# A change to a kernel

A Trainium2 kernel in Tile. Each change is traced through the code before it is run; then its result is given, and at the end why.

## The inputs

From the reference program:

~~~python
D_MODEL = 1024
BATCH = 1
SEQ = 256
DEPTH = 2
D_MIX = D_MODEL
SB_HEAD_DIM = 64
SB_HEADS = (D_MIX // 2) // SB_HEAD_DIM
SB_WIDTH = SB_HEADS * SB_HEAD_DIM
SB_BLOCK = 128
GLA_HEADS = 4
GLA_DV = (D_MIX // 2) // GLA_HEADS
GLA_DK = GLA_DV // 2
GLA_K_WIDTH = GLA_HEADS * GLA_DK
GLA_V_WIDTH = GLA_HEADS * GLA_DV
GLA_RANK = 16
GLA_GATE_NORM = 16.0
GLA_CHUNK = 64
D_IN_PROJ = 3 * SB_WIDTH + 2 * GLA_K_WIDTH + 2 * GLA_V_WIDTH + GLA_RANK
N_GROUPS = 4
EXPERTS_PER_GROUP = 8
TOP_K_IN_GROUP = 2
D_EXPERT = 256
N_MOD = 6
EPS = 1e-6
GRID_W = 64
ROPE_THETA = 10000.0
NEG_INF = -1e30
Q_BLOCK = 128
MLA_HEADS = 4
MLA_Q_RANK = 192
MLA_KV_RANK = 128
MLA_NOPE_DIM = 64
MLA_ROPE_DIM = 32
MLA_V_DIM = 64
DIFF_HEADS = 4
DIFF_QK_DIM = 32
DIFF_V_DIM = 64
SWA_Q_HEADS = 4
SWA_KV_HEADS = 2
SWA_GROUP = SWA_Q_HEADS // SWA_KV_HEADS
SWA_HEAD_DIM = 64
WINDOW = 128
SWA_BLOCK = 128
NA_HEADS = 4
NA_HEAD_DIM = 64
NA_ROWS_MAX = 8
NA_COLS = 16
D_FF = 4 * D_MODEL
def setup_inputs(seed=0):
    out = dict(first_inputs(seed))
    for name, value in second_inputs(seed + 1).items():
        if name != "x":
            out[name + "_2"] = value
    return out
def setup_inputs(seed=0):
    import zlib
    import numpy as np
    out = dict(_drawn_inputs(seed))
    spreads = {}
    factors = {'norm_mix': 2.989,
     'b_gk': 2.969,
     'q_gain': 8.0,
     'k_gain': 5.098,
     'gla_gain': 5.491,
     'b_router_grp': 24.198,
     'b_router_exp': 17.467,
     'mla_q_norm_g_2': 13.916,
     'diff_lambda_k1_2': 2.923,
     'diff_lambda_q2_2': 4.029,
     'diff_lambda_k2_2': 8.0,
     'diff_subln_g_2': 8.728,
     'swa_sinks_2': 8.0,
     'norm_ffn': 5.751,
     'mla_kv_norm_g_2': 3.412,
     'na_rpb_2': 4.207,
     'out_g_mla_2': 6.679,
     'out_g_swa_2': 5.666,
     'out_g_na_2': 6.193,
     'norm2_g_2': 3.384}
    for name, (base, spread) in spreads.items():
        noise = np.random.default_rng([zlib.crc32(name.encode()), seed]).standard_normal(out[name].shape)
        drawn = base * np.exp(spread * noise) if base else spread * noise
        out[name] = __import__('jax').numpy.asarray(drawn.astype(out[name].dtype))
    for name, factor in factors.items():
        out[name] = (out[name] * factor).astype(out[name].dtype)
    return out
~~~

## The kernel

This version passes the check below. Parts that the changes do not touch are left out, as marked.

~~~python
import itertools
import math
from contextlib import ExitStack
import numpy as np
import concourse.bass as bass
from concourse import mybir
F32 = mybir.dt.float32
F32R = mybir.dt.float32r
I32 = mybir.dt.int32
AF = mybir.ActivationFunctionType
ALU = mybir.AluOpType
AX = mybir.AxisListType
PSUM = bass.MemoryType.PSUM
P = 128
S = 256
D = 1024
KT = D // P
# ... lines 18 to 24 stand in the diff
CST = {}
def _cst_layout():
    col = 0
    for name, n in (
        ("ident", 128), ("tri16", 128), ("strict", 128), ("ones", 128), ("iota", 32), ("desc4", 4), ("desc8", 8),
# ... lines 30 to 32 left out
        ("rows", 128),
    ):
        CST[name] = (col, n)
# ... lines 36 to 38 left out
CST_1, CST_2 = CST["end"][0], CST["end2"][0]
SM = {}
def _sm_layout():
    col = 0
    for name, n in (
        ("nm", 8), ("nf", 8), ("qg", 1), ("kg", 1), ("gg", 1), ("rb", 36), ("n1", 8), ("n2", 8),
# ... lines 45 to 51 left out
class Kern:
# ... lines 53 to 56 left out
        self.wp = pool("wp", NSTREAM)
        self.n = 0
        self.pin = False
# ... lines 60 to 65 left out
    def ps(self, tag="tr"):
        return self.pp.tile([P, 512], F32, tag="p_" + tag, name=self.name("p_" + tag), bufs=self.nb[tag])
    def pd(self):
        return self.ps("d")
    def tl(self, pool, shape, tag, dt=F32, bufs=None):
        kw = {} if bufs is None else {"bufs": bufs}
        return pool.tile(shape, dt, tag=tag, name=self.name(tag), **kw)
    def c(self, name):
        a, n = CST[name]
        if a >= CST_1:
            return self.cst2[:, a - CST_1 : a - CST_1 + n]
        return self.cst[:, a : a + n]
    def s(self, l, name, i=None, n=1):
        a, w = SM[name]
        a += l * N_SM
        if i is None:
            return self.sm[:, a : a + w]
        return self.sm[:, a + i : a + i + n]
    def mm(self, out, lhsT, rhs, start, stop, skip=False):
        self.keep(self.nc.tensor.matmul(out, lhsT, rhs, start=start, stop=stop, skip_group_check=skip))
    def tr(self, out, in_, n=P):
# ... lines 87 to 90 left out
    def all(self, gen):
        for _ in gen:
            pass
        return self.got
    def plan(self, items):
        self.items, self.sent, self.ready, self.held = items, 0, [], {}
        self.free = [self.wp] * NSTREAM
    def more(self, pool):
        self.wx = pool
        self.free += [pool] * NMORE
    def pump(self):
        while self.sent < len(self.items) and self.free:
            src, shape, last = self.items[self.sent]
# ... lines 104 to 117 left out
    def next(self):
        self.pump()
        w, pool = self.ready.pop(0)
        self.held[id(w)] = (w, pool)
        return w
# ... lines 123 to 125 left out
    def rstd(self, ss, n, div, pool, rows=P):
# ... lines 127 to 131 left out
        nc.scalar.activation(y, y, AF.Exp, scale=-0.5)
# ... lines 133 to 138 left out
    def x_sq(self, t, h, pool, bufs=None):
        junk = self.tl(pool, [P, 512], "b2", bufs=bufs)
        self.nc.scalar.activation(junk, self.x[:, t, h * 512 : (h + 1) * 512], AF.Square, accum_out=self.xss[:, t, h : h + 1])
    def x_rstd(self, pool):
        sm = self.tl(pool, [P, 2], "x_sm")
        self.nc.vector.tensor_tensor(sm, self.xss[:, :, 0], self.xss[:, :, 1], op=ALU.add)
        return self.rstd(sm, 2, D, pool)
# ... lines 146 to 172 left out
    def dense_feat(self, w, act, tag="d"):
# ... lines 174 to 176 left out
        for half in range(2):
            o = self.ps(tag)
            for f in range(2):
                c0 = (half * 2 + f) * P
# ... lines 181 to 195 left out
        self.nc.vector.tensor_tensor(lo, src, hi.bitcast(F32), op=ALU.subtract)
    def hilo_ps(self, hi, lo, ps, gain=None):
# ... lines 198 to 206 left out
    def setup(self):
# ... lines 208 to 211 left out
        self.cst = self.tl(self.cp, [P, CST_1], "cst")
# ... lines 213 to 222 left out
        nc.scalar.activation(e, cc, AF.Exp, scale=-1.0)
        nc.vector.tensor_scalar(e, e, 1.0, None, op0=ALU.add)
# ... lines 225 to 227 left out
        nc.vector.tensor_copy(self.crep, e[:, :].unsqueeze(2).to_broadcast([P, KT, 32]))
        self.xss = self.tl(self.cp, [P, 2, 2], "xss")
        self.mod = [self.tl(self.cp, [P, 48], f"mod{l}") for l in range(2)]
        self.gf = self.tl(self.fp, [P, D], "gf")
# ... lines 232 to 234 left out
    def small(self, l, queue):
# ... lines 236 to 239 left out
        queue.dma_start(self.gk, d["gk"][l])
        self.rw = self.tl(self.fp, [P, KT, 36], "rw")
        queue.dma_start(self.rw, d["rw"][l])
    def ada(self, l, b, pool, tag="o", tag2="tr"):
        nc = self.nc
        nt = 4 if b < 2 else 2
        ps = self.ps(tag)
        rows = self.tl(pool, [P, 512], "brow", bufs=1)
        nc.scalar.dma_start(rows, self.d["brow"][l, b])
        for j in range(nt):
            w = self.next()
            for kk in range(2):
                for g in range(4):
                    if nt == 4:
                        k, rhs = 2 * j + kk, w[:, kk, g * 512 : (g + 1) * 512]
                    else:
                        i = 2 * kk + g % 2
# ... lines 257 to 266 stand in the diff
            for j in range(4):
                o, u = pt[:, j * n : (j + 1) * n], rows[:, j * P : (j + 1) * P]
                if n == 4:
                    self.mm(o, u, pick, True, True, True)
                else:
                    self.mm(o, u, pick[:, 0::2], True, False, True)
                    self.mm(o, u, pick[:, 1::2], False, True, True)
            nc.vector.tensor_copy(
                self.mod[l][:, b * 16 : b * 16 + 4 * n].rearrange("p (g j) -> p j g", j=4),
# ... lines 276 to 291 stand in the diff
    def mod_cols(self, l, shift, scale, gain, pool):
        nc = self.nc
        A = self.tl(pool, [P, KT], "modA")
        nc.vector.scalar_tensor_tensor(A, self.mod[l][:, scale * 8 : scale * 8 + 8], 1.0, gain, op0=ALU.add, op1=ALU.mult)
        return A, self.mod[l][:, shift * 8 : shift * 8 + 8]
    def xn(self, pool, xn=None):
        r = self.x_rstd(pool)
        parts = []
        for i in range(4):
            cs = slice(i * S, (i + 1) * S)
            u = xn[:, :, cs] if xn is not None else self.tl(pool, [P, 2, S], "b2x", bufs=4)
            self.nc.vector.tensor_scalar(u[:, 0, :], self.x[:, 0, cs], r[:, 0:1], None, op0=ALU.mult)
            self.nc.scalar.activation(u[:, 1, :], self.x[:, 1, cs], AF.Copy, scale=r[:, 1:2])
            parts.append(u)
        return parts
    def transposed(self, src, k0, tag="tr"):
        ps = self.ps(tag)
        for i in range(2):
            for t in range(2):
                self.tr(ps[:, i * S + t * P : i * S + (t + 1) * P], src[:, t, (k0 + i) * P : (k0 + i + 1) * P])
        return ps
    def modulated(self, xn, A, B, pool, act=None, f32=None, xT=None):
        nc = self.nc
        for k2 in range(KT // 2):
            ps = xT[k2] if xT else self.transposed(xn[k2], 0)
            for i in range(2):
                k = 2 * k2 + i
                src, a, b = ps[:, i * S : (i + 1) * S], A[:, k : k + 1], B[:, k : k + 1]
                if f32 is not None and k % 2:
                    nc.vector.tensor_scalar(f32[:, k, :], src, a, b, op0=ALU.mult, op1=ALU.add)
                elif f32 is not None:
                    nc.scalar.activation(f32[:, k, :], src, AF.Identity, scale=a, bias=b)
                else:
                    t = self.tl(pool, [P, S], "b2")
                    nc.scalar.activation(t, src, AF.Identity, scale=a, bias=b)
                    nc.vector.tensor_copy(act[0][:, k, :], t)
                    nc.vector.tensor_tensor(act[1][:, k, :], t, act[0][:, k, :].bitcast(F32), op=ALU.subtract)
    def logsig(self, y, shape, pool, tag):
        nc = self.nc
        a = self.tl(pool, shape, tag + "a", bufs=1)
        nc.scalar.activation(a, y, AF.Abs)
        nc.scalar.activation(a, a, AF.Exp, scale=-1.0)
# ... lines 334 to 337 left out
    def mixer1(self, l):
        nc, tc = self.nc, self.tc
        with ExitStack() as es:
            self.pin = True
# ... lines 342 to 344 left out
            o1 = es.enter_context(tc.tile_pool(name=f"o1{l}", bufs=1))
            self.banks(es, d=2, z=3, o=1, tr=2)
            if l == 0:
                for t in range(2):
                    for h in range(2):
                        self.x_sq(t, h, wk)
                u = self.tl(wk, [P, 2, 512], "b4", bufs=1)[:, 0, 0:384]
                nc.sync.dma_start(u, self.d["cst"][:, CST_2 : CST_2 + 384])
# ... lines 353 to 367 stand in the diff
                for k in range(KT):
                    self.products(o, w, act, [k], 0, KT - 1, 512)
                    if k < KT - 1:
                        yield
                self.done(w)
                self.got = o
                yield
# ... lines 375 to 394 stand in the diff
                for i in range(2):
                    ps = self.transposed(qn, 2 * i)
                    for pr in range(2):
# ... lines 398 to 404 stand in the diff
                w = self.next()
                o = self.dense_feat(w, act, "z")
                self.done(w)
                gqk = self.tl(gp, [P, 4, S], "gqk")
                for i in range(2):
                    nc.scalar.copy(gqk[:, 2 * i : 2 * i + 2, :], o[i].rearrange("p (a b) -> p a b", b=S))
                lrT = self.low_rank(act, wk)
                g = self.gla(l, gqk, gv, lrT, wk, gp, o1)
                steps(ada, 1)
                next(g)
                q = tok()
# ... lines 416 to 423 stand in the diff
                next(g)
                steps(k, 3)
# ... lines 426 to 437 stand in the diff
            for t in range(2):
                nc.scalar.copy(v[:, t, :], self.got[t])
            ms = [None] * 4
            act_of = lambda i: lambda k, ts: (ms[k][:, i, ts] if k < 4 else mg[i][:, k, ts])
            mix = [act_of(0), act_of(1)]
            ws, y = [], []
            def out(h, ks):
                if len(ws) == h:
                    ws.append(self.next())
                    y.append([self.ps("dz"[h]), self.ps("dz"[h])])
                for k in ks:
                    self.products(y[h], ws[h], mix, [k], 0, 3, 512)
                    yield
            def gate():
                yield from tok()
                gr = self.tl(kp, [P, 2, 512], "gr")
                for t in range(2):
                    ls = self.logsig(self.got[t], [P, 512], wk, "ls")
# ... lines 456 to 461 stand in the diff
                self.gla_out(l, self.on, mg)
                yield from out(0, (4, 5, 6, 7, 2))
            mg = None
            fill = gate()
            head = self.stick(l, qkT, v, ms, wk, kp)
            for n in STICK:
                next(head, None)
                for _ in range(n):
                    next(fill)
            for _ in head:
# ... lines 472 to 482 stand in the diff
                    u = self.tl(wk, [P, 512], "b2")
# ... lines 484 to 489 stand in the diff
        z_, sp_, w_, o_ = {}, {}, {}, {}
        def scores(h):
            hs = slice(64 * (h % 2), 64 * (h % 2) + 64)
            z = z_[h] = self.ps("z")
            q, k = qkT[h // 2][hs, 0, :], qkT[h // 2][hs, 1, :]
# ... lines 495 to 500 left out
            nc.scalar.activation(a, a, AF.Exp, scale=-1.0)
            nc.scalar.activation(a, a, AF.Ln, bias=1.0)
            sp = a
            nc.vector.scalar_tensor_tensor(sp, z[:, :384], 0.0, a, op0=ALU.max, op1=ALU.add)
# ... lines 505 to 509 left out
        def sums(h):
            z = z_[h]
            sh, sl = sp_.pop(h)
            for part in (sh, sl):
                self.mm(z[:, 0:S], self.ntri, part[:, 0:S], False, False, True)
                self.mm(z[:, P:S], self.nones, part[:, S:384], False, False, True)
                self.mm(z[:, S:384], self.ntri, part[:, S:384], False, part is sl, True)
            w = w_[h] = self.tl(kp, [P, 384], "s_a", bufs=3)
            nc.scalar.activation(w, z[:, :384], AF.Exp)
        def values(h):
            hs = slice(64 * (h % 2), 64 * (h % 2) + 64)
            w = w_.pop(h)
            if h % 2 == 0:
                o_[0] = self.ps("o")
            o = o_[0]
            self.mm(o[hs, 0:S], v[:, 0, h * 64 : h * 64 + 64], w[:, 0:S], True, False, True)
            self.mm(o[hs, P:S], v[:, 1, h * 64 : h * 64 + 64], w[:, S:384], False, True, True)
            if h % 2:
                m = self.tl(wk, [P, 2, S], "b2x", F32R, bufs=4)
                self.hilo_ps(m[:, 0, :], m[:, 1, :], o[:, :S])
                ms[h // 2] = m
# ... lines 531 to 541 stand in the diff
        for i, (kk, a) in enumerate((kk, a) for kk in range(2) for a in act):
            for g in range(4):
                k = 2 * g + kk
                self.mm(po[32 * g : 32 * g + 32, :S], self.lw[:, k, :], a[:, k, :].bitcast(F32), i == 0, i == 3)
# ... lines 546 to 548 left out
    def gla(self, l, gqk, gv, lrT, wk, gp, o1):
# ... lines 550 to 553 left out
        lg = self.logsig(y, [P, 512], wk, "ls")
        yield
        b = self.ps()
        for f in range(2):
            for t in range(2):
                self.mm(b[:, f * S + t * P : f * S + (t + 1) * P], lg[:, t * S + f * P : t * S + (f + 1) * P],
# ... lines 560 to 562 left out
        bl = self.tl(o1, [P, 8], "g_bl")
# ... lines 564 to 566 left out
        nc.vector.tensor_tensor(kd.rearrange("p (n c) -> p n c", c=64), bl.unsqueeze(2).to_broadcast([P, 8, 64]), b3,
# ... lines 568 to 574 left out
        nc.scalar.activation(enb, b, AF.Exp, scale=-1.0)
# ... lines 576 to 586 left out
        for par in range(2):
            p = self.ps("z")
            for f in range(2):
                for t in range(2):
                    ts = slice(t * P, (t + 1) * P)
                    hs = slice(64 * par, 64 * par + 64)
# ... lines 593 to 609 left out
        for n, src in ((1, kv[1][:, 0:S]), (2, kv[0][:, S:512])):
# ... lines 611 to 615 left out
        for par in range(2):
            for f in range(2):
                h = 2 * f + par
                hs = slice(64 * par, 64 * par + 64)
                for t in range(2):
                    cs = slice((f * 2 + t) * P, (f * 2 + t + 1) * P)
                    self.mm(op[par][:, cs], sc[:, par, f * 2 + t, :], gv[:, t, h * P : (h + 1) * P], True, False, True)
                    for half in range(2):
                        n = 2 * t + half
                        if n:
                            self.mm(op[par][64 * half : 64 * half + 64, cs], qd[hs, f, n * 64 : n * 64 + 64],
                                    st[hs, n - 1, f, :], False, n in (1, 3), True)
        on = self.tl(o1, [P, 2, 512], "g_on")
        ss = self.tl(o1, [P, 8], "g_ss")
        for par in range(2):
            sq = self.tl(wk, [P, 512], "b2")
            nc.scalar.activation(sq, op[par], AF.Square)
            nc.vector.tensor_reduce(ss[:, par * 4 : par * 4 + 4], sq.rearrange("p (a b) -> p a b", b=P), axis=AX.X, op=ALU.add)
            nc.scalar.copy(on[:, par, :], op[par])
        self.on, self.r_on = on, self.rstd(ss, 8, P, o1)
        yield
    def gla_gated(self, l, on, r, gr):
        nc = self.nc
        for par in range(2):
            u = on[:, par, :].rearrange("p (a b) -> p a b", b=P)
            nc.vector.tensor_tensor(u, u, r[:, par * 4 : par * 4 + 4].unsqueeze(2).to_broadcast([P, 4, P]), op=ALU.mult)
# ... lines 642 to 645 left out
    def gla_out(self, l, on, mix):
        for f in range(2):
            ps = self.ps()
            for par in range(2):
                for t in range(2):
                    self.tr(ps[:, par * S + t * P : par * S + (t + 1) * P], on[:, par, (2 * f + t) * P : (2 * f + t + 1) * P])
# ... lines 652 to 743 stand in the diff
            nc.vector.tensor_reduce(cnt, pr[:, 64:96], axis=AX.X, op=ALU.max)
            cnti = self.tl(big, [1, 1], "cnti", I32)
            nc.vector.tensor_copy(cnti, cnt[0:1, :])
            over = self.tl(big, [P, 2, 32], "over")
# ... lines 748 to 753 stand in the diff
                xg = self.tl(wk, [P, KT, P], "xg")
                qs = slice(q * P, (q + 1) * P)
                for k4 in range(2):
                    ps = self.ps("d")
                    for i in range(4):
                        ks = slice((4 * k4 + i) * P, (4 * k4 + i + 1) * P)
                        for t in range(2):
                            self.mm(ps[:, i * P : (i + 1) * P], xn[:, t, ks], pm[:, t, qs], t == 0, t == 1)
                    for i in range(4):
                        k = 4 * k4 + i
                        src = ps[:, i * P : (i + 1) * P]
                        if i % 2:
                            nc.scalar.activation(xg[:, k, :], src, AF.Identity, scale=A[:, k : k + 1], bias=B[:, k : k + 1])
                        else:
                            nc.vector.tensor_scalar(xg[:, k, :], src, A[:, k : k + 1], B[:, k : k + 1], op0=ALU.mult, op1=ALU.add)
                return xg
            def weights(q):
                pc = self.tl(wk, [P, 2, P], "pc")
                for t in range(2):
                    nc.gpsimd.tensor_tensor(pc[:, t, :].rearrange("p (e r) -> p e r", r=CAP),
                                            pm[:, t, q * P : (q + 1) * P].rearrange("p (e r) -> p e r", r=CAP),
                                            comb[:, t, 4 * q : 4 * q + 4].unsqueeze(2).to_broadcast([P, 4, CAP]), op=ALU.mult)
                ps = self.ps("d")
                for t in range(2):
                    self.tr(ps[:, t * P : (t + 1) * P], pc[:, t, :])
                pct = self.tl(wk, [P, S], "pct")
                nc.vector.tensor_copy(pct, ps[:, :S])
# ... lines 781 to 786 stand in the diff
                    w = self.next()
                    for kk in range(2):
                        k = 2 * j + kk
                        for e in range(4):
                            self.mm(pg[32 * e : 32 * e + 32, :], xg[:, k, 32 * e : 32 * e + 32], w[:, e, kk, :],
# ... lines 792 to 797 left out
                nc.scalar.activation(sg, pg[:, 0:256], AF.Silu)
# ... lines 799 to 801 left out
                nc.vector.tensor_tensor(hh, sg, pg[:, 256:512], op=ALU.mult)
                pt = self.ps("d")
                for f in range(2):
                    self.tr(pt[:, f * P : (f + 1) * P], hh[:, f * P : (f + 1) * P])
# ... lines 806 to 808 left out
                for f in range(2):
                    w = self.next()
# ... lines 811 to 815 left out
                ys = self.tl(wk, [P, D], "e_y")
                for h in range(2):
                    hs = slice(h * 512, (h + 1) * 512)
                    nc.vector.tensor_tensor(ys[:, hs], pd[h], gf[:, hs], op=ALU.mult)
                for h in range(2):
                    for t in range(2):
                        self.mm(y[t * 2 + h], pct[:, t * P : (t + 1) * P], ys[:, h * 512 : (h + 1) * 512], q == 0, q == 7)
                if q == 3:
# ... lines 824 to 837 stand in the diff
            for t in range(2):
                nc.vector.tensor_copy(ov[:, t, :], over[:, t, bass.ds(q * 4, 4)])
            for e in range(4):
                es = slice(e * 1024, (e + 1) * 1024)
                for t in range(2):
                    pg = self.ps("g")
                    for j in range(4):
                        w = self.tl(big, [P, 2, 512], "o_w")
                        nc.sync.dma_start(w, wm[l, bass.ds(q, 1), j, :, es].rearrange("a p (k n) -> p (a k) n", n=512))
                        for kk in range(2):
                            k = 2 * j + kk
                            self.mm(pg, hT[:, k, t * P : (t + 1) * P], w[:, kk, :], k == 0, k == KT - 1)
                    sg = self.tl(wk, [P, 256], "e_s")
                    nc.scalar.activation(sg, pg[:, 0:256], AF.Silu)
                    hh = self.tl(wk, [P, 256], "e_h")
                    nc.vector.scalar_tensor_tensor(hh, sg, ov[:, t, e : e + 1], pg[:, 256:512], op0=ALU.mult, op1=ALU.mult)
                    pt = self.ps("d")
                    for f in range(2):
                        self.tr(pt[:, f * P : (f + 1) * P], hh[:, f * P : (f + 1) * P])
                    ht = self.tl(wk, [P, 2, P], "e_t")
                    nc.vector.tensor_copy(ht, pt[:, :S].rearrange("p (f b) -> p f b", b=P))
                    pd = [self.ps("d"), self.ps("d")]
                    for f in range(2):
                        w = self.tl(big, [P, 2, 512], "o_w")
                        nc.sync.dma_start(w, wm[l, bass.ds(q, 1), 4 + f, :, es].rearrange("a p (k n) -> p (a k) n", n=512))
                        for h in range(2):
                            self.mm(pd[h], ht[:, f, :], w[:, h, :], f == 0, f == 1)
                    for h in range(2):
                        hs = slice(h * 512, (h + 1) * 512)
                        u = self.tl(wk, [P, 512], "e_u")
                        nc.vector.tensor_tensor(u, pd[h], gf[:, hs], op=ALU.mult)
                        nc.vector.tensor_tensor(self.x[:, t, hs], self.x[:, t, hs], u, op=ALU.add)
# ... lines 870 to 872 left out
        for k2 in range(KT // 2):
# ... lines 874 to 887 left out
        nc.vector.tensor_tensor(dst, src, cos.unsqueeze(1).to_broadcast([P, heads, dim]), op=ALU.mult)
        nc.vector.tensor_tensor(dst, dst, u, op=ALU.add)
    def softmax(self, src, scale, nm, sm, wk, sink=None):
# ... lines 891 to 904 left out
        ps = self.ps("sc")
# ... lines 906 to 910 left out
        ps = self.ps()
# ... lines 912 to 928 left out
        ps = self.transposed(on, 0)
        for i in range(2):
            self.hilo_ps(mix[0][:, 2 * m + i, :], mix[1][:, 2 * m + i, :], ps[:, i * S : (i + 1) * S], gains[i])
    def mixer_out(self, ov, sm, wk):
# ... lines 933 to 935 left out
        on = self.tl(wk, [P, 2, S], "on")
# ... lines 937 to 939 left out
        sq = self.tl(wk, [P, 512], "b2", bufs=3)
# ... lines 941 to 946 left out
    def mixer2(self, l):
        nc, tc, d = self.nc, self.tc, self.d
        with ExitStack() as es:
# ... lines 950 to 953 left out
            o1 = es.enter_context(tc.tile_pool(name=f"oq{l}", bufs=1))
# ... lines 955 to 974 left out
            A = self.tl(o1, [P, 2, 352], "mA")
# ... lines 976 to 992 left out
            pa, pb = self.ps("tr"), self.ps("ov")
# ... lines 994 to 1003 left out
            qk = self.tl(o1, [P, 2, 8, 96], "tin")
# ... lines 1005 to 1010 left out
                pk = self.ps(("tr", "ov")[t])
# ... lines 1012 to 1029 left out
            for j in (0, 2, 1, 3):
                ps = self.ps(("tr", "sc", "ov", "sc")[j])
# ... lines 1032 to 1034 left out
                src = ps[:96, :].rearrange("p (a b) -> p a b", b=S)
# ... lines 1036 to 1119 left out
            def diff_out(ov):
                r0 = self.tl(wk, [P, 2, 4], "mo_r")
                nc.vector.reciprocal(r0, st[1][1])
                sq = self.tl(wk, [P, 512], "b2", bufs=3)
# ... lines 1124 to 1153 left out
            for i in range(n + LC):
# ... lines 1155 to 1165 left out
                if 0 <= j < n:
# ... lines 1167 to 1169 left out
                    v, c0 = mixers[m][1](h)
# ... lines 1171 to 1188 left out
    def ffn2(self, l):
        nc, tc = self.nc, self.tc
        with ExitStack() as es:
# ... lines 1192 to 1201 left out
            def down(c, u):
                w = self.next()
                for half in range(2):
                    uh, ul = u[half]
                    for f in range(2):
# ... lines 1207 to 1209 left out
                        for t in range(2):
                            ts = slice(f * S + t * P, f * S + (t + 1) * P)
                            for h in range(2):
                                hs = slice(h * 512, (h + 1) * 512)
# ... lines 1214 to 1236 left out
            for h in range(2):
                for t in range(2):
                    xs = self.x[:, t, h * 512 : (h + 1) * 512]
                    nc.vector.scalar_tensor_tensor(xs, y[t * 2 + h], r2[:, t : t + 1], xs, op0=ALU.mult, op1=ALU.add)
                    self.x_sq(t, h, wk)
    def final(self):
        nc, tc = self.nc, self.tc
        with tc.tile_pool(name="fin", bufs=2) as wk:
            g = self.tl(wk, [P, D], "fg")
            nc.scalar.dma_start(g, self.d["fg"].to_broadcast([P, D]))
            r = self.x_rstd(wk)
            o = self.out.rearrange("(t p) f -> p t f", p=P)
            for t in range(2):
                y = self.tl(wk, [P, D], "fo")
# ... lines 1251 to 1254 left out
    def stream(self, d):
        items = []
        def ada(l, b):
            c0, n = ((0, 2048), (2048, 2048), (4096, 1024), (5120, 1024))[b]
            m = 4096 // n
            return [(d["w_ada"][l, j * m * P : (j + 1) * m * P, c0 : c0 + n].rearrange("(k p) n -> p k n", p=P), (m, n))
                    for j in range(KT // m)]
        for l in range(2):
# ... lines 1263 to 1269 stand in the diff
            for j in range(2):
                items.append((d["wo"][l, j].rearrange("p (k n) -> p k n", n=512), (KT, 512)))
            items += ada(l, 3) + (ada(1, 0) if l == 0 else [])
            for q in range(8):
                for j in range(6):
                    src = d["wmoe"][l, q, j]
                    if j < 4:
                        items.append((src.rearrange("p (e k n) -> p e k n", k=2, n=512), (4, 2, 512)))
                    else:
                        items.append((src.rearrange("p (e n) -> p e n", n=D), (4, D)))
        first = len(items)
        for l in range(2):
            items.append((d["wm"][l].rearrange("p (k n) -> p k n", n=352), (KT, 352)))
            for j in range(4):
                items.append((d["w2"][l, j].rearrange("p (k n) -> p k n", n=512), (KT, 512)))
            for j in range(2):
                items.append((d["wo2"][l, j].rearrange("p (k n) -> p k n", n=512), (KT, 512)))
            up = lambda j: items.append((d["wu"][l, j].rearrange("p (k n) -> p k n", n=512), (KT, 512)))
            dn = lambda j: items.append((d["wd"][l, j].rearrange("p (k n) -> p k n", n=D), (4, D)))
            for j in range(8):
                up(j)
                if j:
                    dn(j - 1)
            dn(7)
        return [(src, shape, i >= first) for i, (src, shape) in enumerate(items)]
    def run(self):
        self.plan(self.stream(self.d))
        first = ExitStack()
        self.more(first.enter_context(self.tc.tile_pool(name="wx", bufs=NMORE)))
        self.fp = first.enter_context(self.tc.tile_pool(name="fp", bufs=1))
        self.setup()
        steps = [("mix0", lambda: self.mixer1(0)), ("moe0", lambda: self.moe(0)),
# ... lines 1302 to 1313 left out
def _constants():
# ... lines 1315 to 1340 left out
    m1 = np.where(i[None, :] >= i[:, None], 0.0, NEG)
# ... lines 1342 to 1382 left out
def layout(a):
# ... lines 1384 to 1408 left out
    for l in range(2):
        gu = np.concatenate([a["w_gate"][l], a["w_up"][l]], axis=-1).reshape(8, 4, 4, 2, P, 512)
        wm[l, :, :4] = gu.transpose(0, 2, 4, 1, 3, 5).reshape(8, 4, P, 4096)
        dn = a["w_down"][l].reshape(8, 4, 2, P, D)
# ... lines 1413 to 1415 left out
    b0, c0, d0 = 352, 1120, 1632
# ... lines 1417 to 1453 left out
~~~

## The check

Each version is built for the chip and then run in the instruction-level simulator with its race detector on. The run must end, and the outputs must be finite and agree with the reference within bounds. A version can fail by a data race, a semaphore race, a deadlock, NaN or inf, wrong values, a read of memory that it has not written, or a refusal by the build. The simulator fills memory that was never written with NaN and refuses most reads of bytes that still belong to an earlier tile. Tile gives a tile its slot at its first write; tiles of one tag take their slots in the order in which the code first writes them, while other ready work may be reordered; a deadlock over slots is found when the kernel is built.

## Change 1, to the kernel above

~~~diff
--- before.py
+++ after.py
@@ -18,7 +18,7 @@
 EPS = 1e-6
 CAP = 32
 NEG = -1e30
-STICK = (2, 2, 2, 2, 0, 1, 1, 1, 1)
+STICK = (1,) * 18
 FILLS = (1, 1, 1, 1, 1, 1, 1, 1, 1, 1, 0, 1, 0, 0, 0, 1, 0, 0, 0, 1)
 NSTREAM = 3
 NMORE = 4
@@ -257,10 +257,19 @@
                         k, rhs = 4 * j + i, w[:, i, (g // 2) * 512 : (g // 2 + 1) * 512]
                     self.mm(ps[32 * g : 32 * g + 32, :], self.crep[:, k, :], rhs, j == 0 and kk == 0, j == nt - 1 and kk == 1)
             self.done(w)
-            if j < nt - 1:
-                yield
-        nc.vector.tensor_tensor(rows, ps, rows, op=ALU.add)
-        if b < 3:
+            if j == nt - 1 and b < 3:
+                nc.vector.tensor_tensor(rows, ps, rows, op=ALU.add)
+            elif j == nt - 1:
+                u = self.tl(pool, [P, 512], "acc")
+                nc.scalar.copy(u, ps)
+            yield
+        if b == 3:
+            pick = self.tl(pool, [P, P], "rows")
+            c0, n = CST["rows"]
+            nc.scalar.dma_start(pick, self.d["cst"][:, c0 : c0 + n])
+            nc.vector.tensor_tensor(rows, u, rows, op=ALU.add)
+            self.gate(rows, [slice(0, 64), slice(64, 128)], pick, self.gf, "d")
+        else:
             pt = self.ps(tag2)
             pick = self.c("ident").rearrange("p (g r) -> p g r", r=32)[:, :, 0]
             n = nt
@@ -276,16 +285,11 @@
                 pt[:, : 4 * n].rearrange("p (j g) -> p j g", g=n),
             )
         if b == 1:
-            self.gm = self.gate(rows, [slice(0, 1), slice(32, 33)], self.c("ones"), self.tl(pool, [P, D], "gate"))
-        if b == 3:
-            pick = self.tl(pool, [P, P], "rows")
-            c0, n = CST["rows"]
-            nc.scalar.dma_start(pick, self.d["cst"][:, c0 : c0 + n])
-            self.gate(rows, [slice(0, 64), slice(64, 128)], pick, self.gf)
+            self.gm = self.gate(rows, [slice(0, 1), slice(32, 33)], self.c("ones"), self.tl(pool, [P, D], "gate"), "tr")
         yield
-    def gate(self, rows, parts, pick, dst):
+    def gate(self, rows, parts, pick, dst, tag):
         for h, rs in enumerate(parts):
-            pg = self.ps()
+            pg = self.ps(tag)
             self.mm(pg, pick[rs, :], rows[rs, :], True, True)
             self.nc.scalar.copy(dst[:, h * 512 : (h + 1) * 512], pg)
         return dst
@@ -353,15 +357,17 @@
                 nc.vector.tensor_copy(self.cstr[:, 0:384], u)
                 nc.vector.tensor_copy(self.identr, self.c("ident"))
             xn = self.xn(wk)
+            ada = itertools.chain(self.ada(l, 1, o1), self.ada(l, 2, o1, "tr"))
             xT = None
             if l == 0:
                 xT = [self.transposed(xn[k2], 0, ("tr", "z")[k2 % 2]) for k2 in range(KT // 2)]
                 for _ in self.ada(0, 0, o1, "o", "d"):
                     pass
+            else:
+                next(ada)
             A, B = self.mod_cols(l, 0, 1, self.s(l, "nm"), o1)
             act = self.acts(ap)
             self.modulated(xn, A, B, wk, act, xT=xT)
-            ada = itertools.chain(self.ada(l, 1, o1), self.ada(l, 2, o1))
             def tok():
                 w = self.next()
                 o = [self.pd(), self.pd()]
@@ -375,20 +381,19 @@
             def steps(gen, n):
                 for _ in range(n):
                     next(gen)
-            def qk(j):
+            def qk():
                 qn = self.tl(wk, [P, 2, 512], "b4", bufs=1)
                 ss = self.tl(wk, [P, 16], "qk_ss")
                 for t in range(2):
+                    nc.scalar.copy(qn[:, t, :], self.got[t])
+                for t in range(2):
                     sq = self.tl(wk, [P, 512], "b2")
-                    nc.scalar.activation(sq, self.got[t], AF.Square)
+                    nc.scalar.activation(sq, qn[:, t, :], AF.Square)
                     nc.vector.tensor_reduce(ss[:, t * 8 : t * 8 + 8], sq.rearrange("p (h e) -> p h e", e=64),
                                             axis=AX.X, op=ALU.add)
                 r = self.rstd(ss, 16, 64, wk)
-                for t in range(2):
-                    nc.vector.tensor_tensor(
-                        qn[:, t, :].rearrange("p (h e) -> p h e", e=64),
-                        self.got[t].rearrange("p (h e) -> p h e", e=64),
-                        r[:, t * 8 : t * 8 + 8].unsqueeze(2).to_broadcast([P, 8, 64]), op=ALU.mult)
+                u = qn.rearrange("p t (h e) -> p (t h) e", e=64)
+                nc.vector.tensor_tensor(u, u, r.unsqueeze(2).to_broadcast([P, 16, 64]), op=ALU.mult)
                 return qn
             def qk_T(j, qn):
                 gain = self.qg8[:, l : l + 1] if j == 0 else self.s(l, "kg")
@@ -398,7 +403,7 @@
                         nc.scalar.activation(qkT[2 * i + pr][:, j, :], ps[:, pr * S : (pr + 1) * S], AF.Copy, scale=gain)
             with tc.tile_pool(name=f"gp{l}", bufs=1) as gp:
                 o = self.all(tok())
-                steps(ada, 1)
+                steps(ada, 1 - l)
                 gv = self.tl(gp, [P, 2, 512], "gv")
                 for t in range(2):
                     nc.scalar.copy(gv[:, t, :], o[t])
@@ -416,8 +421,8 @@
                 steps(q, 3)
                 next(g)
                 steps(q, 5)
-                qn = qk(0)
-                steps(ada, 2)
+                qn = qk()
+                steps(ada, 1)
                 next(g)
                 k = tok()
                 steps(k, 1)
@@ -426,12 +431,15 @@
                 next(g)
                 qkT = [self.tl(wk, [P, 2, S], "b2x", bufs=4) for _ in range(4)]
                 qk_T(0, qn)
-                steps(k, 4)
-                qn = qk(1)
-                steps(ada, 2)
+                steps(k, 2)
+                steps(ada, 1)
+                steps(k, 2)
+                qn = qk()
             kp = es.enter_context(tc.tile_pool(name=f"kp{l}", bufs=1))
             v_ = tok()
-            steps(v_, 6)
+            steps(v_, 3)
+            steps(ada, 1)
+            steps(v_, 3)
             qk_T(1, qn)
             steps(v_, 2)
             v = self.tl(kp, [P, 2, 512], "v")
@@ -456,6 +464,7 @@
                     nc.scalar.activation(ls, ls, AF.Exp)
                     nc.vector.tensor_tensor(gr[:, t, :], ls, self.got[t], op=ALU.mult)
                 self.gla_gated(l, self.on, self.r_on, gr)
+                yield from ada
                 yield from out(0, (0, 1))
                 nonlocal mg
                 mg = self.acts(ap)
@@ -472,11 +481,7 @@
                 pass
             for _ in fill:
                 pass
-            for _ in out(1, (0, 4, 5, 6, 7, 1, 2)):
-                pass
-            for h in range(2):
-                for _ in out(h, (3,)):
-                    pass
+            def residual(h):
                 self.done(ws[h])
                 hs = slice(h * 512, (h + 1) * 512)
                 for t in range(2):
@@ -484,6 +489,11 @@
                     nc.vector.tensor_tensor(u, y[h][t], self.gm[:, hs], op=ALU.mult)
                     nc.vector.tensor_tensor(self.x[:, t, hs], self.x[:, t, hs], u, op=ALU.add)
                     self.x_sq(t, h, wk)
+            self.all(out(1, (0, 4, 5, 6, 7)))
+            self.all(out(0, (3,)))
+            residual(0)
+            self.all(out(1, (1, 2, 3)))
+            residual(1)
             self.pin = False
     def stick(self, l, qkT, v, ms, wk, kp):
         nc = self.nc
@@ -531,11 +541,12 @@
         for i in range(10):
             if i < 8:
                 scores(i)
-            if i > 1:
-                values(i - 2)
             yield
             if 0 < i < 9:
                 sums(i - 1)
+            yield
+            if i > 1:
+                values(i - 2)
     def low_rank(self, act, wk):
         nc = self.nc
         po = self.ps()
@@ -652,92 +663,116 @@
             ks = slice(4 + 2 * f, 6 + 2 * f)
             self.hilo_ps(mix[0][:, ks, :].rearrange("p a b -> p (a b)"),
                          mix[1][:, ks, :].rearrange("p a b -> p (a b)"), ps, self.s(l, "gg"))
-    def first_max(self, src, n, desc, pool, tag):
+    def first_max(self, src, shape, desc, pool, tag):
         nc = self.nc
-        m = self.tl(pool, [P, 2], tag + "m")
+        lead = shape[1:-1]
+        up = lambda u: u.unsqueeze(len(shape) - 1).to_broadcast(shape)
+        d = self.c(desc).unsqueeze(1)
+        d = (d if len(lead) == 1 else d.unsqueeze(1)).to_broadcast(shape)
+        m = self.tl(pool, [P] + lead, tag + "m")
         nc.vector.tensor_reduce(m, src, axis=AX.X, op=ALU.max)
-        oh = self.tl(pool, [P, 2, n], tag + "o")
-        nc.vector.tensor_tensor(oh, src, m.unsqueeze(2).to_broadcast([P, 2, n]), op=ALU.is_equal)
-        nc.vector.tensor_tensor(oh, oh, desc.unsqueeze(1).to_broadcast([P, 2, n]), op=ALU.mult)
-        i = self.tl(pool, [P, 2], tag + "i")
+        oh = self.tl(pool, shape, tag + "o")
+        nc.vector.tensor_tensor(oh, src, up(m), op=ALU.is_equal)
+        nc.vector.tensor_tensor(oh, oh, d, op=ALU.mult)
+        i = self.tl(pool, [P] + lead, tag + "i")
         nc.vector.tensor_reduce(i, oh, axis=AX.X, op=ALU.max)
-        nc.vector.tensor_tensor(oh, oh, i.unsqueeze(2).to_broadcast([P, 2, n]), op=ALU.is_equal)
+        nc.vector.tensor_tensor(oh, oh, up(i), op=ALU.is_equal)
         return m, oh
     def moe(self, l):
         nc, tc = self.nc, self.tc
         with ExitStack() as es:
+            self.pin = True
             big = es.enter_context(tc.tile_pool(name=f"mb{l}", bufs=1))
             wk = es.enter_context(tc.tile_pool(name=f"mw{l}", bufs=2))
             route = ExitStack()
             self.banks(route, d=4, tr=4)
             A, B = self.mod_cols(l, 3, 4, self.s(l, "nf"), big)
             gf = self.gf
-            xn = self.tl(big, [P, 2, D], "xn")
-            parts = self.xn(wk, xn)
+            gate = self.ada(l, 3, big, "d")
+            more = self.ada(1, 0, big, "d") if l == 0 else iter(())
+            pb = self.ps("d")
+            for k in range(KT):
+                self.mm(pb[0:1, 0:36], B[:, k : k + 1], self.rw[:, k, :], k == 0, k == KT - 1, True)
+            bw = self.tl(big, [1, 36], "bw")
+            nc.vector.tensor_copy(bw, pb[0:1, 0:36])
+            next(gate)
+            self.mm(pb[:, 64:100], self.c("ones")[0:1, :], bw, True, True, True)
+            lb = self.tl(big, [P, 36], "lb")
+            nc.vector.tensor_tensor(lb, pb[:, 64:100], self.s(l, "rb"), op=ALU.add)
+            if l == 0:
+                next(gate)
             hT = self.tl(big, [P, KT, S], "hT")
-            self.modulated(parts, A, B, wk, None, hT)
-            pl = self.ps()
+            for k2 in range(KT // 2):
+                ps = self.transposed(self.x, 2 * k2)
+                for i in range(2):
+                    k = 2 * k2 + i
+                    src, a = ps[:, i * S : (i + 1) * S], A[:, k : k + 1]
+                    if i:
+                        nc.vector.tensor_scalar(hT[:, k, :], src, a, None, op0=ALU.mult)
+                    else:
+                        nc.scalar.activation(hT[:, k, :], src, AF.Copy, scale=a)
+            next(more, None)
+            pl = self.ps("d")
             for t in range(2):
                 for k in range(KT):
                     self.mm(pl[:, t * 64 : t * 64 + 36], hT[:, k, t * P : (t + 1) * P], self.rw[:, k, :], k == 0, k == KT - 1, True)
+            r = self.x_rstd(wk)
+            xn = self.tl(big, [P, 2, D], "xn")
             lg = self.tl(big, [P, 2, 36], "lg")
-            nc.vector.tensor_tensor(lg, pl[:, :P].rearrange("p (t e) -> p t e", e=64)[:, :, 0:36],
-                                    self.s(l, "rb").unsqueeze(1).to_broadcast([P, 2, 36]), op=ALU.add)
+            for t in range(2):
+                nc.vector.scalar_tensor_tensor(lg[:, t, :], pl[:, t * 64 : t * 64 + 36], r[:, t : t + 1], lb, op0=ALU.mult, op1=ALU.add)
+            if l:
+                next(gate)
+            for _ in range(3):
+                next(more, None)
             gl = lg[:, :, 0:4]
             el = lg[:, :, 4:36].rearrange("p t (g e) -> p t g e", e=8)
-            gmx, goh = self.first_max(gl, 4, self.c("desc4"), big, "f1")
-            sel4 = self.tl(big, [P, 2, 4, 8], "sel4")
-            nc.vector.tensor_tensor(sel4, el, goh.unsqueeze(3).to_broadcast([P, 2, 4, 8]), op=ALU.mult)
-            sel = self.tl(big, [P, 2, 8], "sel")
-            nc.vector.tensor_reduce(sel, sel4.rearrange("p t g e -> p t e g"), axis=AX.X, op=ALU.add)
-            m1, oh1 = self.first_max(sel, 8, self.c("desc8"), big, "f2")
-            s2 = self.tl(big, [P, 2, 8], "s2")
-            nc.vector.scalar_tensor_tensor(s2, oh1, -3e38, sel, op0=ALU.mult, op1=ALU.add)
-            m2, oh2 = self.first_max(s2, 8, self.c("desc8"), big, "f3")
-            oh = self.tl(big, [P, 2, 8], "oh")
-            nc.vector.tensor_tensor(oh, oh1, oh2, op=ALU.add)
+            E = [P, 2, 4, 8]
+            m1, oh1 = self.first_max(el, E, "desc8", big, "f2")
+            gmx, goh = self.first_max(gl, [P, 2, 4], "desc4", big, "f1")
+            s2 = self.tl(big, E, "s2")
+            nc.vector.scalar_tensor_tensor(s2, oh1, -3e38, el, op0=ALU.mult, op1=ALU.add)
+            m2, oh2 = self.first_max(s2, E, "desc8", big, "f3")
             msk = self.tl(big, [P, 2, 32], "msk")
-            g4 = [goh[:, t, :].unsqueeze(2).to_broadcast([P, 4, 8]) for t in range(2)]
-            for t in range(2):
-                nc.vector.tensor_tensor(msk[:, t, :].rearrange("p (g e) -> p g e", e=8), g4[t],
-                                        oh[:, t, :].unsqueeze(1).to_broadcast([P, 4, 8]), op=ALU.mult)
-            for part in [(l, 3)] + ([(1, 0)] if l == 0 else []):
-                for _ in self.ada(*part, big, "d"):
-                    pass
-            pr = self.ps()
+            m4 = msk.rearrange("p t (g e) -> p t g e", e=8)
+            nc.vector.tensor_tensor(m4, oh1, oh2, op=ALU.add)
+            nc.vector.tensor_tensor(m4, m4, goh.unsqueeze(3).to_broadcast(E), op=ALU.mult)
+            pr = self.ps("d")
             self.mm(pr[:, 0:32], self.c("strict"), msk[:, 0, :], True, True)
             self.mm(pr[:, 32:64], self.c("ones"), msk[:, 0, :], True, False)
             self.mm(pr[:, 32:64], self.c("strict"), msk[:, 1, :], False, True)
+            for t in range(2):
+                for h in range(2):
+                    hs = slice(h * 512, (h + 1) * 512)
+                    nc.scalar.activation(xn[:, t, hs], self.x[:, t, hs], AF.Copy, scale=r[:, t : t + 1])
             rk = self.tl(big, [P, 2, 32], "rk")
             nc.vector.tensor_scalar(rk, msk, -1024.0, 1024.0, op0=ALU.mult, op1=ALU.add)
             nc.vector.tensor_tensor(rk, rk, pr[:, 0:64].rearrange("p (t e) -> p t e", e=32), op=ALU.add)
             pm = self.tl(big, [P, 2, 32 * CAP], "pm")
-            for e0 in range(0, 32, 8):
+            def places(e0):
                 for t in range(2):
                     nc.vector.tensor_tensor(pm[:, t, e0 * CAP : (e0 + 8) * CAP].rearrange("p (e r) -> p e r", r=CAP),
                                             self.c("iota").unsqueeze(1).to_broadcast([P, 8, CAP]),
                                             rk[:, t, e0 : e0 + 8].unsqueeze(2).to_broadcast([P, 8, CAP]), op=ALU.is_equal)
+            places(0)
             ge = self.tl(big, [P, 2, 4], "ge")
             nc.vector.tensor_tensor(ge, gl, gmx.unsqueeze(2).to_broadcast([P, 2, 4]), op=ALU.subtract)
             nc.scalar.activation(ge, ge, AF.Exp)
             gs = self.tl(big, [P, 2], "gs")
             nc.vector.tensor_reduce(gs, ge, axis=AX.X, op=ALU.add)
-            e2 = self.tl(big, [P, 2], "e2")
+            e2 = self.tl(big, [P, 2, 4], "e2")
             nc.vector.tensor_tensor(e2, m2, m1, op=ALU.subtract)
             nc.scalar.activation(e2, e2, AF.Exp)
-            dn = self.tl(big, [P, 2], "dn")
-            nc.vector.scalar_tensor_tensor(dn, e2, 1.0, gs, op0=ALU.add, op1=ALU.mult)
+            dn = self.tl(big, [P, 2, 4], "dn")
+            nc.vector.scalar_tensor_tensor(dn, e2, 1.0, gs.unsqueeze(2).to_broadcast([P, 2, 4]), op0=ALU.add, op1=ALU.mult)
             nc.vector.reciprocal(dn, dn)
+            nc.vector.tensor_tensor(dn, dn, goh, op=ALU.mult)
             nc.vector.tensor_tensor(e2, e2, dn, op=ALU.mult)
-            cb = self.tl(big, [P, 2, 8], "cb")
-            nc.vector.tensor_tensor(cb, oh1, dn.unsqueeze(2).to_broadcast([P, 2, 8]), op=ALU.mult)
-            cb2 = self.tl(big, [P, 2, 8], "cb2")
-            nc.vector.tensor_tensor(cb2, oh2, e2.unsqueeze(2).to_broadcast([P, 2, 8]), op=ALU.mult)
-            nc.vector.tensor_tensor(cb, cb, cb2, op=ALU.add)
             comb = self.tl(big, [P, 2, 32], "comb")
-            for t in range(2):
-                nc.vector.tensor_tensor(comb[:, t, :].rearrange("p (g e) -> p g e", e=8), g4[t],
-                                        cb[:, t, :].unsqueeze(1).to_broadcast([P, 4, 8]), op=ALU.mult)
+            c4 = comb.rearrange("p t (g e) -> p t g e", e=8)
+            nc.vector.tensor_tensor(c4, oh1, dn.unsqueeze(3).to_broadcast(E), op=ALU.mult)
+            nc.vector.tensor_tensor(s2, oh2, e2.unsqueeze(3).to_broadcast(E), op=ALU.mult)
+            nc.vector.tensor_tensor(c4, c4, s2, op=ALU.add)
             self.mm(pr[:, 64:96], self.c("ones"), msk[:, 0, :], True, False)
             self.mm(pr[:, 64:96], self.c("ones"), msk[:, 1, :], False, True)
             cnt = self.tl(big, [P, 1], "cnt")
@@ -748,6 +783,8 @@
             nc.vector.scalar_tensor_tensor(over, rk, float(CAP) - 0.5, comb, op0=ALU.is_gt, op1=ALU.mult)
             if l == 0:
                 self.small(1, nc.scalar)
+            for _ in more:
+                pass
             route.close()
             self.banks(es, y=4, g=1, d=3)
             def gather(q):
@@ -781,6 +818,11 @@
                 return pct
             y = [self.ps("y") for _ in range(4)]
             xg = gather(0)
+            for _ in gate:
+                pass
+            for e0 in (8, 16, 24):
+                places(e0)
+            self.pin = False
             for q in range(8):
                 pg = self.ps("g")
                 for j in range(4):
@@ -824,14 +866,20 @@
                     v = nc.values_load(cnti[0:1, 0:1], min_val=0, max_val=S,
                                        skip_runtime_bounds_check_because="a count of the 256 tokens")
                     with tc.If(v > CAP):
-                        self.overflow(l, hT, over, gf, wk, big)
+                        self.overflow(l, hT, xn, A, B, over, gf, wk, big)
             for h in range(2):
                 for t in range(2):
                     xs = self.x[:, t, h * 512 : (h + 1) * 512]
                     nc.vector.tensor_tensor(xs, y[t * 2 + h], xs, op=ALU.add)
                     self.x_sq(t, h, wk)
-    def overflow(self, l, hT, over, gf, wk, big):
+    def overflow(self, l, hT, xn, A, B, over, gf, wk, big):
         nc, tc = self.nc, self.tc
+        for k2 in range(KT // 2):
+            ps = self.transposed(xn, 2 * k2, "d")
+            for i in range(2):
+                k = 2 * k2 + i
+                nc.vector.tensor_scalar(hT[:, k, :], ps[:, i * S : (i + 1) * S], A[:, k : k + 1], B[:, k : k + 1],
+                                        op0=ALU.mult, op1=ALU.add)
         wm = self.d["wmoe"]
         with tc.For_i(0, 8, 1) as q:
             ov = self.tl(big, [P, 2, 4], "o_ov")
@@ -1263,7 +1311,10 @@
             if l == 0:
                 items += ada(0, 0)
             more = ada(l, 1) + ada(l, 2)
-            for j, n in ((4, 1), (3, 1), (0, 2), (1, 2), (2, 0), (5, 0)):
+            if l:
+                items += more[:1]
+                more = more[1:]
+            for j, n in ((4, 1 - l), (3, 1), (0, 1), (1, 1), (2, 0), (5, 2)):
                 items.append((d["wi"][l, j].rearrange("p (k n) -> p k n", n=512), (KT, 512)))
                 items += more[:n]
                 more = more[n:]
~~~

### Trace

1. Hunks in order.
- `STICK` becomes eighteen ones.
- `ada`: a yield after every weight. For b==3, PSUM is copied to a new tile "acc", and the tail runs later.
- `gate` takes a PSUM tag.
- `mixer1`: `ada` is chained earlier, layer 1 steps it early, and `ada(l,2)` moves from bank tag "o" to "tr".
- `qk`: copies `got` into "b4" and scales it in place. Step counts change.
- `gate()` in `mixer1` gains `yield from ada`. The `out`/`residual` order changes.
- `stick`: two yields per trip, with `values` last.
- `first_max` and the routing work per group on [P,2,4,8].
- `moe`: `gate` and `more` are two interleaved `ada` generators on pool `big`. `hT` loses rstd and bias, `lb` is new, `xn` is written later, and `gate` ends after `route.close()`.
- `overflow` rebuilds `hT`. `stream` is reordered.

2. Does the weight order match? For b=1 `ada` yields 4+1 times, for b=2 2+1 times. Layer 0 consumes wi4, a, wi3, a, wi0, a, wi1, a (inside k), wi2. Step five takes no weight (the tail of b=1). Then come wi5, a, a, and wo. The stream gives (4,1),(3,1),(0,1),(1,1),(2,0),(5,2): the same. Layer 1 takes one a first, then wi4, wi3, a, wi0, a, wi1, a, wi2, wi5, a, a, and `items += more[:1]` with `1 - l` gives that. In `moe` of layer 0, two `gate` weights and then four `more` weights match `ada(l, 3) + ada(1, 0)`. Closed.

3. Does `next(fill)` run out, or use `ms[k]` while it is None? `fill` yields 8 (tok) + 3 (ada 2) + 2 + 5 = 18, equal to the length of `STICK`. `values(h)` runs in head call 2h+7, so `ms[0]` comes at call 9, `ms[1]` at 13, `ms[2]` at 17 and `ms[3]` at 21. `fill` uses k=0 at call 12, k=1 at 13 (head goes first) and k=2 at 18. k=3 comes after `for _ in head`. Closed with no slack at k=1, but legally.

4. Accumulation flags: `out(0)` goes 0,1,4,5,6,7,2,3 and `out(1)` goes 0,4,5,6,7,1,2,3. Each begins with k=0 and ends with k=3, the start and stop arguments. `residual(0)` reads `y[0]` only after k=3.

5. Stick slots: w is tagged "s_a" with `bufs=3`. `sums(i-1)` writes w(i-1) while w(i-2) waits for `values(i-2)`. Two are live, which fits. Bank "z": z(i) and z(i-1) are live, of three. Bank "o" has one slot: `ada(l,1)` frees it at its fourth step, before `values(0)`. `ada(l,2)` uses two "tr" banks, and in that span `stick` takes only "z" and "o". Whether the left-out lines of `gla` take "o" while layer 1 holds it cannot be seen.

6. `qk`: `qn.rearrange("p t (h e) -> p (t h) e", e=64)` merges stride 512 = 8*64. It is multiplied in place by r of 16 columns, matching the 16 heads over both t. "b4" with `bufs=1` is free, since `qk_T(0, qn)` is issued before the second `qk()`.

7. Router mathematics: logits = r·(x·A·W) + B·W + rb. `pb[0:1, 0:36]` sums B·W over k. The ones row spreads `bw` to 128 partitions at columns 64:100 with its own start. The Trainium skill's PSUM page says a start clears bits and not data, and columns 0:36 are already copied into `bw`. `scalar_tensor_tensor(lg, pl, r, lb)` has one PSUM tensor input. The group mask enters through `dn * goh` and `m4 * goh`, which gives the same combination weights. Within `first_max`, `up(m)` unsqueezes at index 3 for a four-dimensional shape and at 2 for a three-dimensional one. Legal.

8. `xn` is written by four ScalarE activations before `gather(0)`. `overflow` gets A, B and `xn`, which are all written. It writes `hT` before the loop reads it. Closed.

9. Buffers of the two `ada` generators in `moe(0)`. Both run `rows = self.tl(pool, [P, 512], "brow", bufs=1)` with pool `big`. Trip 1: `next(gate)` creates rowsG and its DMA writes the only slot. The second `next(gate)` copies `ps` into `u` and yields, and rowsG stays unread. Then `next(more, None)` creates rowsM in the same tag with one slot, first written by `nc.scalar.dma_start(rows, ...)`. When does rowsG end?

10. The readers of rowsG are `nc.vector.tensor_tensor(rows, u, rows, op=ALU.add)` and the two matmuls in `self.gate(rows, ..., self.gf, "d")`. All three are traced in `for _ in gate`, after `route.close()`, the new `self.banks(es, y=4, g=1, d=3)` and `gather(0)`. A slot is released only after all accessors, so the DMA of rowsM must wait for these matmuls. Could reordering alone satisfy this? Only if they do not depend on rowsM.

11. The matmuls write `pg = self.ps("d")` from the new PSUM pool. Route holds d=4 and tr=4, all eight banks, and the new pool also takes 4+1+3 = 8. So the new pool reuses the banks of `route`, which must be released first.

12. Releases inside `route`: the fourth `next(more)` makes the b=0 generator run `tensor_tensor(rows, ps, rows)`, the last reader of its "d" bank. It needs rowsM. `for _ in more` then writes `pt = self.ps("tr")` by matmuls from rowsM and copies it to `self.mod[1]`. Both belong to `route` and precede its close.

13. The circle: DMA of rowsM → slot of rowsG → gate matmuls into the new "d" → banks of `route` → `ps` and `pt` of `more` → rowsM. Can bank placement break it? `gather(0)` takes two "d" tiles and `gate` two more, four tiles over three slots. It would escape only if releases were per bank and those tiles avoided the banks of `ps` and `pt`. `pt` has not even been written at that point, yet it belongs to the closed pool. If the pool is handed over as a whole, no order works.

14. Was the copy "acc" enough? It frees the PSUM bank of `gate` before `route.close()`, but leaves rowsG alive. Layer 1 has `more = iter(())`, so only layer 0 is affected. The old code exhausted `(l, 3)` before `(1, 0)` began, so "brow" never overlapped.

15. SBUF: "acc" adds 2048 bytes and the [P,2,4,8] tiles 256 bytes each. The growth is small, and the total cannot be formed.

16. Ranking: the single "brow" slot shared by two interleaved generators, closed into a cycle through the PSUM pool, is met while the kernel is being built. Everything else traced closes. The forecast is a slot deadlock, with some doubt left about how finely pool banks are handed over.

Verdict before the run: it deadlocks (chance of passing: 30 in 100).

### Result

The version deadlocked.

~~~text
DeadlockException: Deadlock detected!
Tile brow_362_1650 (needed by I-1651, InstDMACopy from kernel.py::248) is waiting for a slot of tag 'brow' of pool 'mb0' (bufs=1); all of that tag's slots are held by brow_351_1593.
Tile pc_460_2152 (needed by I-2153, InstTensorTensor from kernel.py::810) is waiting for a slot of tag 'pc' of pool 'mw0' (bufs=2); all of that tag's slots are held by pc_420_1924, pc_440_2038.
Tile w_413_1865 (needed by I-1866, InstDMACopy from kernel.py::115) is waiting for a slot of tag 'w' of pool 'wx' (bufs=4); all of that tag's slots are held by w_341_1552, w_352_1603, w_354_1616, w_363_1660.
Tile w_429_1951 (needed by I-1952, InstDMACopy from kernel.py::115) is waiting for a slot of tag 'w' of pool 'wp' (bufs=3); all of that tag's slots are held by w_372_1703, w_373_1713, w_374_1723.
If the tiles on a line above must be live at the same time, raise bufs= for their tag or give some of them another tag.
  line 1501, in kernel: with _tile.TileContext(nc) as tc, ExitStack() as ctx:
~~~

## Trying a fix

Steps 9 to 13 found this circle: brow_362_1650 is the tile of `more`, brow_351_1593 that of `gate`, in 'brow' of 'mb0' (bufs=1). The repair must end the older tile's reads before `more` starts; adding it into "acc" does so without another slot.

~~~diff
--- before.py
+++ after.py
@@ -262,5 +262,5 @@
             elif j == nt - 1:
                 u = self.tl(pool, [P, 512], "acc")
-                nc.scalar.copy(u, ps)
+                nc.vector.tensor_tensor(u, ps, rows, op=ALU.add)
             yield
         if b == 3:
@@ -268,6 +268,5 @@
             c0, n = CST["rows"]
             nc.scalar.dma_start(pick, self.d["cst"][:, c0 : c0 + n])
-            nc.vector.tensor_tensor(rows, u, rows, op=ALU.add)
-            self.gate(rows, [slice(0, 64), slice(64, 128)], pick, self.gf, "d")
+            self.gate(u, [slice(0, 64), slice(64, 128)], pick, self.gf, "d")
         else:
             pt = self.ps(tag2)
~~~

The last reader of the first "brow" tile now runs in the second `next(gate)`, before `next(more, None)`, so the slot is released without the new PSUM pool. "acc" holds the same sum and feeds the late matmuls; no tile is added. The add has one PSUM input. The remaining risk is a second fault in left-out lines of `gla`, hidden until the build gets past this circle. Chance of passing: 77 in 100.

The patched version passed the check.

The run confirms that ending the reads of `rows` early removes the deadlock, and no second fault showed; the patched version was not run on a chip. The patch cures the fault for the check. It gives up the ScalarE copy: the bank of `gate` is now released by a VectorE add that also waits for the "brow" DMA. The older reads need not end before `more` starts: by the code, a second "brow" slot would break the circle too, if SBUF has room for it.

## Why change 1 failed

The message gives the rule: tiles of one tag that must be live together need more slots or another tag. With one slot, the earlier tile's last reader must not wait, even indirectly, on work that needs the later tile. Before the change, `for _ in self.ada(*part, big, "d")` ran the b=3 generator to its end before the b=0 one began, so one "brow" slot was enough.

The message names no PSUM tile, so the closing link through the banks of `route` is likely, not shown. The waits for `pc` and `w` are likely consequences further down the queue: they went away with the "brow" wait.

On a chip. The build stops while the instructions are being ordered, so no program exists and nothing reaches a chip.

The trace in hindsight. The forecast was right. Steps 9 and 10 decided it: one "brow" slot and the late readers of `gate`. Steps 11 to 13 give a likely route back through the PSUM pool. The recounts hold: 18 yields in `fill` against 18 in `STICK`, `ms` at head calls 9, 13, 17 and 21, 4+4 and 4+1+3 banks, and two "d" tiles in `gather(0)` plus two in `gate`. Step 13 rested on a guess about whole-pool handover, which the result fits but does not confirm: the left-out body of `keep`, with `self.pin` set, may also hold the matmuls of `gate` behind those of `pt`. Step 5 left open whether left-out `gla` lines take "o". The patched version passed with the same code there, so that doubt is settled. So is step 15's unformed space total, since the patch adds and removes no tile.

To carry over. When interleaved generators share a tag that has fewer slots than they have tiles open at once, list the last reader of the tile whose slot is reused and check whether it waits, even through a PSUM pool opened after another is closed, on work that needs the later tile.
